# Transformer block: adaptive modulation, gated mixing, attention, shared and routed experts

A Trainium2 kernel in raw Bass, and a series of changes to it. Each change is traced through the code, then its result is given.

The kernel runs one transformer block on 512 tokens: modulation vectors, a spatially gated branch beside an attention branch, an output projection, then a shared expert and 64 routed experts. Each engine has its own instruction list, and hand-placed semaphores, most of them raised on completion, order the engines. Large products split a float32 operand into a rounded high part (mostly scalar engine; vector engine for `h1hi` and `acthi`) and a low remainder (vector engine and GpSimd), and matmuls accumulate in the eight banks of `ps`. Routed experts run in blocks of 128 gathered rows, with weight slots alternating and the stages of neighbouring blocks overlapped. Results are scattered to `y_rows`, reloaded into `yall`, summed over nine slices, normalized and added to the residual in `xs`.

## The inputs

The reference program's inputs, by name, type and shape:

~~~text
x: float32 [1, 512, 1024]
c: float32 [1, 1024]
w_ada: float32 [1, 1024, 6144]
b_ada: float32 [1, 6144]
g_pre_mix: float32 [1, 1024]
w_in: float32 [1, 1024, 2560]
ln_sgu_g: float32 [1, 512]
ln_sgu_b: float32 [1, 512]
w_spatial: float32 [1, 4, 128, 128]
b_spatial: float32 [1, 4, 128]
g_branch: float32 [1, 1024]
w_out: float32 [1, 1024, 1024]
g_post_mix: float32 [1, 1024]
g_pre_ffn: float32 [1, 1024]
w_router: float32 [1, 1024, 64]
router_bias: float32 [1, 64]
w_gate: float32 [1, 64, 1024, 256]
w_up: float32 [1, 64, 1024, 256]
w_down: float32 [1, 64, 256, 1024]
ws_gate: float32 [1, 1024, 256]
ws_up: float32 [1, 1024, 256]
ws_down: float32 [1, 256, 1024]
g_post_ffn: float32 [1, 1024]
~~~

## The kernel

This version passes the check below. Parts that the changes do not touch are left out, as marked.

~~~python
from contextlib import ExitStack
import concourse.bass as bass
from concourse import mybir
F32 = mybir.dt.float32
F32R = mybir.dt.float32r
BF16 = mybir.dt.bfloat16
I32 = mybir.dt.int32
U32 = mybir.dt.uint32
ALU = mybir.AluOpType
ACT = mybir.ActivationFunctionType
AX_X = mybir.AxisListType.X
P = 128
D = 1024
T = 512
TT = T // P
KD = D // P
KH = KD // 2
WO_RING = 3
DG = 512
GROUPS = 4
HEADS = 8
HD = 64
CHUNK = 64
E = 64
TOPK = 8
EG = 8
EPG = E // EG
TOPG = 4
F = 256
KF = F // P
SCALE_ROUTED = 2.5
EPS = 1e-6
NEG = -1.0e30
CAP = 40.0
BANK = 512
OVER = TOPK * T // P
COLS = E + OVER + 2
VC = 6
BIG_ROW = 1 << 17
POOL_K = 2
def block_kernel(nc, x, c, w_ada, b_ada, g_pre_mix, w_in, ln_sgu_g, ln_sgu_b, w_spatial, b_spatial,
                 g_branch, w_out, g_post_mix, g_pre_ffn, w_router, router_bias, w_gate, w_up,
                 w_down, ws_gate, ws_up, ws_down, g_post_ffn, out):
    with ExitStack() as ctx:
        def sem(name):
            return ctx.enter_context(nc.semaphore(name))
        base = 16512
        def at(name, shape, dt, off):
            return nc.alloc_sbuf_tensor_at(name, shape, dt, offset=base + off)
        KB = 1024
# ... lines 51 to 179 left out
        ps = ctx.enter_context(nc.psum_tensor("ps", [P, 8 * BANK], F32))
        def bank(b, n=1):
            return ps[:, b * BANK:(b + n) * BANK]
        h_rows = nc.dram_tensor("h_rows", [T, D], F32, kind="Internal").ap()
        y_rows = nc.dram_tensor("y_rows", [9 * T, D], F32, kind="Internal").ap()
# ... lines 185 to 218 left out
        h1_dve = sem("h1_dve")
        wsp_tr = sem("wsp_tr")
        wsp_ok = sem("wsp_ok")
        proj_mm = sem("proj_mm")
        proj_ev = sem("proj_ev")
# ... lines 224 to 252 left out
        ssg_ok = sem("ssg_ok")
        sact_ok = sem("sact_ok")
        sat_tr = sem("sat_tr")
        sat_ev = sem("sat_ev")
# ... lines 257 to 278 left out
        gathered = sem("gathered")
        ht_tr = sem("ht_tr")
        hthi_ok = sem("hthi_ok")
        htlo_ok = sem("htlo_ok")
        gu_mm = sem("gu_mm")
        silu_ok = sem("silu_ok")
        act_ok = sem("act_ok")
        at_tr = sem("at_tr")
        acthi_ok = sem("acthi_ok")
        actlo_ok = sem("actlo_ok")
        dn_mm = sem("dn_mm")
        y_ok = sem("y_ok")
        idxs_ok = sem("idxs_ok")
        scattered = sem("scattered")
        v_loop = sem("v_loop")
        y_in = [sem(f"y_in{t}") for t in range(TT)]
        ysum_ok = sem("ysum_ok")
        out_ok = sem("out_ok")
        out_done = sem("out_done")
        ada_v = w_ada.rearrange("(p k) n -> p k n", k=KD)
        win_v = w_in.rearrange("(p k) n -> p k n", k=KD)
        wo_v = w_out.rearrange("(k p) n -> p k n", p=P)
        wg_v = w_gate.rearrange("e (p k) f -> e p (k f)", k=KD)
        wu_v = w_up.rearrange("e (p k) f -> e p (k f)", k=KD)
        wd_v = w_down.rearrange("e (p k) n -> e p (k n)", k=KF)
        y_v = y_rows.rearrange("(r t p) n -> t p r n", r=9, p=P)
        SC1, SH1, GA1, SC2, SH2, GA2 = 1, 0, 2, 4, 3, 5
        def ada_slot(n):
            slots = [m % 3 if m < 9 else m % 2 for m in range(n + 1)]
            same = [m for m in range(n + 1) if slots[m] == slots[n]]
            return slots[n], len(same), same[-2] if len(same) > 1 else None
        CHUNKS = [SC1, SH1, GA1, SC2, SH2, GA2]
        COLG = [DG, 0, 2 * DG, 2 * DG + 512, 2 * DG + 1024]
        PIECES = 2 * len(COLG)
        H1_BANK = [0, 1, 2, 3, 4, 5, 6, 4]
        H2_BANK = [6, 2, 0, 4]
        SH_BANK = [3, 0, 1, 3]
        ZOFF = {3: 0, 2: 512, 0: 896, 1: 1024}
        ZW = {t: P * (t + 1) for t in range(TT)}
        AOFF = {j: ZOFF[TT - 1 - j] for j in range(TT)}
        AW = {j: T - P * j for j in range(TT)}
        ST_X, ST_VS, ST_V, ST_G, ST_S, ST_O = range(6)
        def part(tile, slot, piece, c0, c1):
            if isinstance(slot, int):
                return tile[:, slot, piece, c0:c1]
            return tile[:, bass.ds(slot, 1), piece, c0:c1].rearrange("p s f -> p (s f)")
        def pair_out(ac, A, ct):
            ac.wait_ge(o_mm, 2 * ct + 2)
            if ct >= 1:
                ac.wait_ge(ss_mm, ct)
            A(sq[:, :], bank(6), ACT.Square)
            A(mixhi[1][:, ct, :], bank(6), ACT.Copy, scale=gb[:, 4 + ct:5 + ct]).then_inc(o_ev, 1)
        block = ctx.enter_context(nc.Block())
        @block.sync
        def _(sp):
            sp.dma_start(c_col[:, :], c.rearrange("(p k) -> p k", k=KD)).then_inc(c_in, 16)
            for n in range(4 * len(CHUNKS)):
# ... lines 336 to 339 left out
                slot, _, before = ada_slot(n)
                if before is not None:
                    sp.wait_ge(ada_used, before + 1)
                if n == 16:
# ... lines 344 to 357 left out
            def load_piece(e, slot, sems, p_):
                sp.dma_start(raw[:, slot, p_, :], (wg_v, wu_v, wd_v)[p_][bass.ds(e, 1)].rearrange("e p f -> p (e f)"))\
                  .then_inc(sems[p_], 16)
# ... lines 361 to 364 left out
            def freed(n):
                sp.wait_ge(lo_dve, n)
                sp.wait_ge(lo_pool, n)
# ... lines 368 to 388 left out
                    load(i * 2 + s, s, w_in_sem[s], lambda p_: freed(i * 6 + (3 * s - 5 + p_)))
            sp.wait_ge(over_ok, 1)
            n = sp.value_load(nover[0:1, 0:1], min_val=0, max_val=OVER)
            with sp.If(n > 0):
                with sp.Fori(0, n) as j:
                    e = sp.value_load(eid[0:1, bass.ds(j, 1)], min_val=0, max_val=E - 1)
                    load(e, 0, wx_in, lambda p_: freed(j * 3 + (3 * (E - 1) + 1 + p_)))
            sp.wait_ge(scattered, n * 16 + 16 * E)
            for t in range(TT):
                if t == 0:
                    sp.wait_ge(ysh_out[0], 16 * TT // 2)
                    sp.wait_ge(ysh_out[1], 16 * TT // 2)
                sp.dma_start(yall[:, t], y_v[t]).then_inc(y_in[t], 16)
            for t in range(TT):
                sp.wait_ge(out_ok, t + 1)
                sp.dma_start(out[t * P:(t + 1) * P, :], xs[:, t, :]).then_inc(out_done, 16)
            sp.wait_ge(out_done, 16 * TT)
        @block.gpsimd
        def _(gp):
            step = [0]
            def then(ins):
                step[0] += 1
                ins.then_inc(pool_step, 1)
                gp.wait_ge(pool_step, step[0])
            last_row, last_routed = gp.to_reg(T - 1), gp.to_reg(TOPK * T - 1)
            def pick(tile, op, fill, pattern, mult, base_=0):
                return gp.affine_select(out=tile, in_=tile, compare_op=op, fill=fill, base=base_,
                                        pattern=pattern, channel_multiplier=mult)
            gp.memset(ones[:, :], 1.0)
# ... lines 418 to 452 left out
            for j in range(2 * KD):
                gp.wait_ge(wohi_ok, j + 1)
                cols = slice((j % 2) * 512, (j % 2 + 1) * 512)
                gp.tensor_tensor(wolo[:, j // 2, cols], woraw[:, j % WO_RING], wohi[:, j // 2, cols].bitcast(F32),
                                 ALU.subtract).then_inc(wolo_ok, 1)
            gp.wait_ge(o_mm, HEADS)
            gp.wait_ge(a_ok, HEADS)
            gp.dma_start(wsgu[:, 0], ws_gate.rearrange("(p k) f -> p k f", k=KD)).then_inc(wsgu_in, 16)
            gp.dma_start(wsgu[:, 1], ws_up.rearrange("(p k) f -> p k f", k=KD)).then_inc(wsgu_in, 16)
# ... lines 462 to 478 left out
            def scatter(b):
                gp.wait_ge(y_ok, b + 1)
                gp.wait_ge(idxs_ok, b + 1)
                gp.sem_inc(scatter_go, 1)
                gp.indirect_dma_start(out=y_rows, out_offset=bass.IndirectOffsetOnAxis(ap=idxs[:, 0:1], axis=0),
                                      in_=ysb[:, :], in_offset=None,
                                      bounds_check=last_routed, oob_is_err=False).then_inc(scattered, 16)
            def low_raw(b, wslot, rslot, piece):
                gp.wait_ge(hi_ok, b * 3 + (piece + 1))
                c0 = 2048 - POOL_K * 256
                gp.tensor_tensor(part(wlo, wslot, piece, c0, 2048), raw[:, rslot, piece, c0:2048],
                                 part(whi, wslot, piece, c0, 2048).bitcast(F32), ALU.subtract)\
                  .then_inc(lo_pool, 1)
            def one(b, wslot, rslot, first):
                low_raw(b, wslot, rslot, 0)
                low_raw(b, wslot, rslot, 1)
                gather(b + 1)
                low_raw(b, wslot, rslot, 2)
                if first != 0 and first != 1:
                    scatter(b - 2)
# ... lines 499 to 502 left out
            for p_ in range(3):
                gp.wait_ge(hi_ok, p_ + 1)
                gp.tensor_tensor(part(wlo, 0, p_, 0, 2048), raw[:, 0, p_, :],
                                 part(whi, 0, p_, 0, 2048).bitcast(F32), ALU.subtract).then_inc(lo_pool, 1)
            gp.wait_ge(idx_ok, 1)
            gp.indirect_dma_start(out=hg[:, :, :].rearrange("p k q -> p (k q)"), out_offset=None,
# ... lines 509 to 521 left out
                    gp.tensor_copy(vtab[:, :, bass.ds(j + E, 1), :].rearrange("p t b v -> p t (b v)"),
                                   vtab[:, :, bass.ds(e, 1), :].rearrange("p t b v -> p t (b v)"))
            gp.sem_inc(fill_ok, 1)
            one(3, 1, 1, 2)
            with gp.Fori(2, E // 2) as i:
                for s in range(2):
                    one(i * 2 + s, s, s, 2)
            with gp.If(n > 0):
                with gp.Fori(E, n + E) as b:
                    one(b, b % 2, 0, 2)
            scatter(n + (E - 2))
            scatter(n + (E - 1))
        @block.scalar
        def _(ac):
            A = nc.scalar.activation
            step = [0]
            def then(ins):
                step[0] += 1
                ins.then_inc(a_step, 1)
                ac.wait_ge(a_step, step[0])
            def load(dst, src):
                ac.dma_start(dst, src).then_inc(vec_in, 16)
            def load_row(dst, src):
                ac.dma_start(dst, src).then_inc(row_in, 16)
            load(bsc[:, :], b_ada[SC1 * D:(SC1 + 1) * D].rearrange("(p k) -> p k", k=KD))
# ... lines 547 to 565 left out
            for t in range(TT):
                A(z1[:, t].rearrange("p k q -> p q k"), xs[:, t, :].rearrange("p (q k) -> p q k", k=KD),
                  ACT.Copy, scale=rs[:, ST_X, t:t + 1]).then_inc(z_ok, 1)
            def piece_high(i):
                ac.wait_ge(win_in[i % 2], 16 * (i // 2 + 1))
                if i >= 2:
                    ac.wait_ge(proj_mm, 4 * (i - 1))
                A(wphi[:, i % 2], wraw[:, i % 2], ACT.Copy).then_inc(wphi_ok, 1)
            ac.wait_ge(ab_ok, 1)
            for k in range(KD):
# ... lines 576 to 582 left out
            def evacuate(g):
                for m in range(4):
# ... lines 585 to 590 left out
                    elif g == 2:
                        ins = A(qt[:, m, :], src, ACT.Copy, scale=HD ** -0.5)
                    elif g == 3:
                        ins = A(kt[:, m, :], src, ACT.Copy)
                    else:
                        ins = A(vv[:, m, :], src, ACT.Copy)
                    ins.then_inc(proj_ev, 1)
            def gated_out(k):
                ac.wait_ge(og_tr, k + 1)
                A(mixhi[0][:, k, :], bank(4 + k % 2), ACT.Copy, scale=gb[:, k:k + 1]).then_inc(og_ev, 1)
            piece_high(1)
            piece_high(2)
# ... lines 603 to 636 left out
            for h in range(HEADS + 1):
# ... lines 638 to 643 left out
                if h >= 1:
                    g = h - 1
                    ac.wait_ge(att_tr, g + 1)
                    if g >= 2:
                        ac.wait_ge(o_mm, g - 1)
                    A(at_sb[:, g % 2, :], ps[:, 3 * BANK:3 * BANK + 1280], ACT.Copy).then_inc(a_ok, 1)
                if h < HEADS:
                    for n in (2 * h, 2 * h + 1):
                        ac.wait_ge(wo_in[n % WO_RING], 16 * (n // WO_RING + 1))
                        A(wohi[:, n // 2, (n % 2) * 512:(n % 2 + 1) * 512], woraw[:, n % WO_RING], ACT.Copy)\
                            .then_inc(wohi_ok, 1)
                if h >= 3 and h % 2 == 1:
# ... lines 656 to 658 left out
            def shared_silu(t):
                ac.wait_ge(sgu_mm, t + 1)
                if t >= 1:
                    ac.wait_ge(sact_ok, t)
                A(sg[:, :], bank(SH_BANK[t])[:, 0:F], ACT.Silu).then_inc(ssg_ok, 1)
            def shared_evac(t):
                ac.wait_ge(sat_tr, t + 1)
                if t >= 2:
                    ac.wait_ge(sdn_mm, t - 1)
                A(sht[:, t % 2], bank(6)[:, 0:F].rearrange("p (k q) -> p k q", k=KF), ACT.Copy)\
                    .then_inc(sat_ev, 1)
            def shared_rows(t):
                ac.wait_ge(sdn_mm, t + 1)
                if t >= 2:
                    ac.wait_ge(ysh_out[t % 2], 16)
                A(ysh[t % 2][:, :], bank(4, 2), ACT.Copy).then_inc(sdn_ev, 1)
            def high(b, wslot, rslot, piece, landed):
                ac.wait_ge(*landed)
                A(part(whi, wslot, piece, 0, 2048), raw[:, rslot, piece, :], ACT.Copy).then_inc(hi_ok, 1)
            def branch_g(t):
                ac.wait_ge(wo_mm, t + 1)
# ... lines 680 to 684 left out
                b0 = (t % 2) * 4
                A(o_sb[:, t % 2, :], bank(b0, 2), ACT.Copy, scale=rs[:, ST_G, t:t + 1]).then_inc(wo_a, 1)
            def squares_s(t):
                ac.wait_ge(wo_o, t + 1)
                A(junk[:, :], o_sb[:, t % 2, :], ACT.Square, accum_out=stat[:, ST_S, t:t + 1]).then_inc(sumsq, 1)
            def squares_o(t):
                ac.wait_ge(wo_x, t + 1)
                A(junk[:, :], xs[:, t, :], ACT.Square, accum_out=stat[:, ST_O, t:t + 1]).then_inc(sumsq, 1)
            def rows_out(t):
                ac.wait_ge(h2_tr, t + 1)
                A(h2t[:, :, t * P:(t + 1) * P], bank(H2_BANK[t], 2).rearrange("p (k q) -> p k q", k=KD), ACT.Copy)\
                    .then_inc(h2_ev, 1)
            for t in range(TT):
# ... lines 698 to 711 left out
            shared_silu(0)
            high(0, 0, 0, 0, (w_in_sem[0][0], 16))
            rows_out(TT - 1)
            ac.wait_ge(lg_mm, 1)
            A(scores[:, :, :], ps[:, 2 * BANK:2 * BANK + TT * E].rearrange("p (t e) -> p t e", t=TT),
              ACT.Sigmoid).then_inc(sig_ok, 1)
            high(0, 0, 0, 1, (w_in_sem[0][1], 16))
            shared_evac(0)
            shared_silu(1)
            shared_rows(0)
            shared_evac(1)
            high(0, 0, 0, 2, (w_in_sem[0][2], 16))
            shared_silu(2)
            shared_rows(1)
            shared_evac(2)
            shared_silu(3)
            shared_rows(2)
            shared_evac(3)
            ac.wait_ge(ht_tr, 1)
            A(hthi[:, :, :], bank(0, 2).rearrange("p (k q) -> p k q", k=KD), ACT.Copy).then_inc(hthi_ok, 1)
            shared_rows(3)
            def silu(b):
                ac.wait_ge(gu_mm, b + 1)
                A(sg[:, :], bank(2)[:, 0:F], ACT.Silu).then_inc(silu_ok, 1)
            def ht_high(b):
                ac.wait_ge(ht_tr, b + 1)
                A(hthi[:, :, :], bank(0, 2).rearrange("p (k q) -> p k q", k=KD), ACT.Copy).then_inc(hthi_ok, 1)
            def y_out(b):
                ac.wait_ge(scattered, b * 16)
                A(ysb[:, :], bank(4, 2), ACT.Copy).then_inc(y_ok, 1)
            def one(b, wslot, rslot, landed, first):
                high(b, wslot, rslot, 0, landed[0])
                high(b, wslot, rslot, 1, landed[1])
                if first == 1:
                    ac.wait_ge(gu_mm, b)
                    A(sg[:, :], bank(2)[:, 0:F], ACT.Silu).then_inc(silu_ok, 1)
                else:
                    silu(b - 1)
                ht_high(b)
                if first >= 2:
                    ac.wait_ge(dn_mm, b - 1)
                high(b, wslot, rslot, 2, landed[2])
                if first == 2:
                    A(ysb[:, :], bank(4, 2), ACT.Copy).then_inc(y_ok, 1)
                if first > 2:
                    y_out(b - 2)
# ... lines 758 to 775 left out
            for t in range(TT):
                ac.wait_ge(ysum_ok, t + 1)
                A(junk[:, :], yall[:, t, 0, :], ACT.Square, accum_out=stat[:, ST_S, t:t + 1]).then_inc(sumsq, 1)
                take_root(ST_S, t, t + 1)
        @block.tensor
        def _(pe):
            mm = pe.matmul
            def transpose(o, i):
                return pe.transpose(o, i, ident[:, :])
# ... lines 785 to 829 left out
            def mix(g):
                if g >= 2:
                    pe.wait_ge(og_ok, g - 1)
                mm(bank(4 + g % 2), wspt[:, g, :], v_sb[:, :, g * P:(g + 1) * P], start=True, stop=True)\
                    .then_inc(mixed_mm, 1)
            def gated_tr(k):
# ... lines 836 to 843 left out
            pe.wait_ge(vec_in, 16 * 6)
            for g in range(GROUPS):
                ins = transpose(bank(4)[:, g * P:(g + 1) * P], wsp[:, g, :])
            ins.then_inc(wsp_tr, 1)
            project(2)
            project(3)
# ... lines 850 to 852 left out
            modulation_row(3)
            pe.wait_ge(wsp_ok, 1)
            pe.wait_ge(vn_ok, 1)
            mix(0)
# ... lines 857 to 861 left out
            modulation_row(4)
            pe.wait_ge(og_ok, GROUPS)
            gated_tr(0)
            gated_tr(1)
# ... lines 866 to 873 left out
            def scores_mm(h):
                r0, ct = HD * (h % 2), h // 2
                if h >= 1:
                    pe.wait_ge(beta_ok, 2 * h)
                for t in (3, 2, 0, 1):
                    mm(ps[:, ZOFF[t]:ZOFF[t] + ZW[t]], qt[r0:r0 + HD, ct, t * P:(t + 1) * P],
                       kt[r0:r0 + HD, ct, 0:ZW[t]], start=(t != 0), stop=True, skip_group_check=True)
                for t in (3, 2, 0, 1):
                    o = ZOFF[t] + P * t
                    ins = mm(ps[:, o:o + P], identb[:, :], negmask[:, :], start=False, stop=True,
                             skip_group_check=True)
                ins.then_inc(z_mm, 1)
            def weights_tr(h):
                pe.wait_ge(att_ok, h + 1)
                if h >= 1:
                    pe.wait_ge(a_ok, h)
                for t in range(TT):
                    for j in range(t + 1):
                        o = 3 * BANK + AOFF[j] + P * (t - j)
                        i = ZOFF[t] + P * j
                        ins = transpose(ps[:, o:o + P], beta[:, h % 2, i:i + P])
                ins.then_inc(att_tr, 1)
            def values_mm(h):
                r0, ct = HD * (h % 2), h // 2
                pe.wait_ge(a_ok, h + 1)
                if h % 2 == 0 and h >= 2:
                    pe.wait_ge(o_lo, ct)
                for j in range(TT):
                    ins = mm(bank(6)[r0:r0 + HD, j * P:T], vv[:, j, h * HD:(h + 1) * HD],
                             at_sb[:, h % 2, AOFF[j]:AOFF[j] + AW[j]], start=(j == 0), stop=(j == TT - 1),
                             skip_group_check=True)
                ins.then_inc(o_mm, 1)
            def squares_mm(ct):
                pe.wait_ge(o_ev, ct + 1)
                for t in range(TT):
                    ins = mm(ps[:, 7 * BANK + 4 * t + ct:7 * BANK + 4 * t + ct + 1], sq[:, t * P:(t + 1) * P],
                             ones[:, 0:1], start=True, stop=True)
                ins.then_inc(ss_mm, 1)
            for h in range(HEADS + 2):
                if h < HEADS:
                    scores_mm(h)
                if h >= 2:
                    values_mm(h - 2)
                if 1 <= h <= HEADS:
                    weights_tr(h - 1)
                if h >= 4 and h % 2 == 0:
                    squares_mm((h - 4) // 2)
            squares_mm(3)
            def out_proj(t):
                b0 = (t % 2) * 4
                if t == 0:
                    pe.wait_ge(wolo_ok, 2 * KD)
                    pe.wait_ge(o_lo, 4)
                if t == 1:
                    pe.wait_ge(rs_sb_ok, 1)
                if t >= 2:
                    pe.wait_ge(wo_o, t - 1)
# ... lines 931 to 940 left out
            def h2_transposes(t):
                pe.wait_ge(h2_ok, t + 1)
                pe.wait_ge(wo_o, (2, 3, 3, 4)[t])
                for k in range(KD):
                    ins = transpose(ps[:, H2_BANK[t] * BANK + k * P:H2_BANK[t] * BANK + (k + 1) * P],
                                    h2p[:, t % 2, k, :])
                ins.then_inc(h2_tr, 1)
            def router(t):
                pe.wait_ge(h2_ev, t + 1)
                for k in range(KD):
                    ins = mm(ps[:, 2 * BANK + t * E:2 * BANK + (t + 1) * E], h2t[:, k, t * P:(t + 1) * P],
                             wr[:, k, :], start=(k == 0), stop=(k == KD - 1))
                if t == TT - 1:
                    ins.then_inc(lg_mm, 1)
            def shared_up(t):
                if t == 3:
                    pe.wait_ge(sact_ok, 1)
                for k in range(KD):
                    ins = mm(bank(SH_BANK[t]), h2t[:, k, t * P:(t + 1) * P], wsgu[:, :, k, :],
                             start=(k == 0), stop=(k == KD - 1))
                ins.then_inc(sgu_mm, 1)
            def shared_tr(t):
                pe.wait_ge(sact_ok, t + 1)
                if t == 0:
                    pe.wait_ge(h2_ok, TT)
                for k in range(KF):
                    ins = transpose(bank(6)[:, k * P:(k + 1) * P], act_s[:, k, :])
                ins.then_inc(sat_tr, 1)
            def shared_down(t):
                pe.wait_ge(sat_ev, t + 1)
                if t >= 1:
                    pe.wait_ge(sdn_ev, t)
                for hf in range(2):
                    for k in range(KF):
                        ins = mm(bank(4 + hf), sht[:, t % 2, k, :], wsd[:, k, hf * 512:(hf + 1) * 512],
                                 start=(k == 0), stop=(k == KF - 1))
                ins.then_inc(sdn_mm, 1)
            def positions():
                pe.wait_ge(sel_ok, 1)
                for t in range(TT):
                    for t2 in range(t + 1):
                        ins = mm(ps[:, 7 * BANK + t * E:7 * BANK + (t + 1) * E], (ustrb if t2 == t else onesb)[:, :],
                                 selb[:, t2, :], start=(t2 == 0), stop=(t2 == t))
                ins.then_inc(cnt_mm, 1)
            def indices(b):
                pe.wait_ge(onehot_ok, b + 1)
                for t in range(TT):
                    ins = mm(ps[:, 7 * BANK:7 * BANK + VC], s_onehot[:, t, :], vcur[:, t, :],
                             start=(t == 0), stop=(t == TT - 1))
                ins.then_inc(idx_mm, 1)
            def rows_in(b):
                pe.wait_ge(gathered, b * 16 + 16)
                for k in range(KD):
                    ins = transpose(ps[:, k * P:(k + 1) * P], hg[:, k, :])
                ins.then_inc(ht_tr, 1)
            def wpart(tile, slot, lo, n_, k):
                if n_ == 2:
                    v = tile[:, slot, 0:2, k * F:(k + 1) * F] if isinstance(slot, int) else \
                        tile[:, bass.ds(slot, 1), 0:2, k * F:(k + 1) * F].rearrange("p s g f -> p (s g) f")
                    return v
                return part(tile, slot, 2, k * 512, (k + 1) * 512)
            def gate_up(b, slot):
                pe.wait_ge(lo_dve, b * 3 + 2)
                pe.wait_ge(lo_pool, b * 3 + 2)
                pe.wait_ge(htlo_ok, b + 1)
                for k in range(KD):
                    hi, lo = wpart(whi, slot, 0, 2, k), wpart(wlo, slot, 0, 2, k)
                    mm(bank(2), hthi[:, k, :], hi, start=(k == 0), stop=False)
                    mm(bank(2), hthi[:, k, :], lo, start=False, stop=False)
                    ins = mm(bank(2), htlo[:, k, :], hi, start=False, stop=(k == KD - 1))
                ins.then_inc(gu_mm, 1)
            def down(b, slot, first=False):
# ... lines 1013 to 1017 left out
                for k in range(KF):
                    for st, w in ((acthi, whi), (acthi, wlo), (actlo, whi)):
                        for hf in range(2):
                            ins = mm(bank(4 + hf), st[:, k, :], wpart(w, slot, 2, 1, 2 * k + hf),
                                     start=(k == 0 and st is acthi and w is whi),
                                     stop=(k == KF - 1 and st is actlo))
                ins.then_inc(dn_mm, 1)
            def acts_tr(b):
# ... lines 1026 to 1029 left out
            def one(b, slot, prev, first):
                gate_up(b, slot)
                rows_in(b + 1)
                if first >= 1:
                    down(b - 1, prev, first == 1)
                indices(b + 2)
                acts_tr(b)
            out_proj(0)
# ... lines 1038 to 1044 left out
            pe.wait_ge(wsgu_in, 32)
            shared_up(0)
            pe.wait_ge(wr_in, 16)
            router(0)
            router(1)
            router(2)
            h2_transposes(3)
            router(3)
            shared_tr(0)
            shared_up(1)
            pe.wait_ge(wsd_in, 16)
            shared_down(0)
            shared_tr(1)
            shared_up(2)
            positions()
            shared_down(1)
            shared_tr(2)
            indices(0)
            shared_up(3)
            indices(1)
            shared_down(2)
            shared_tr(3)
            rows_in(0)
            shared_down(3)
            for t in range(TT):
                ins = mm(ps[0:E, 6 * BANK:6 * BANK + 1], selb[:, t, :], onesb[:, 0:1],
                         start=(t == 0), stop=(t == TT - 1))
            ins.then_inc(count_mm, 1)
            one(0, 0, 1, 0)
            pe.wait_ge(ext_ok, 1)
            mm(ps[0:E, 6 * BANK + 1:6 * BANK + 2], ustrb[0:E, 0:E], extb[:, :], start=True, stop=True)
            mm(ps[0:1, 6 * BANK + 2:6 * BANK + 3], extb[:, :], onesb[0:E, 0:1], start=True, stop=True)\
                .then_inc(start_mm, 1)
            one(1, 1, 0, 1)
            pe.wait_ge(selx_ok, 1)
# ... lines 1080 to 1092 left out
        def _(v):
            V = nc.vector
            step = [0]
            def then(ins):
                step[0] += 1
                ins.then_inc(v_step, 1)
                v.wait_ge(v_step, step[0])
            sums = [0]
            vars_ = [0]
            def factor(st, width, c0=0, c1=TT, src=None, wait=True):
                if wait:
                    sums[0] += 1
                    v.wait_ge(sumsq, sums[0])
                vv_, rr, r = var[:, st, c0:c1], root[:, st, c0:c1], rs[:, st, c0:c1]
                V.tensor_scalar(vv_, stat[:, st, c0:c1] if src is None else src, 1.0 / width, EPS,
                                ALU.mult, ALU.add).then_inc(var_ok, 1)
                vars_[0] += 1
                v.wait_ge(root_ok, vars_[0])
                then(V.reciprocal(r, rr))
                then(V.tensor_tensor(nt[:, c0:c1], r, r, ALU.mult))
                then(V.tensor_tensor(nt[:, c0:c1], nt[:, c0:c1], vv_, ALU.mult))
                then(V.tensor_scalar(nt[:, c0:c1], nt[:, c0:c1], -0.5, 1.5, ALU.mult, ALU.add))
                then(V.tensor_tensor(r, r, nt[:, c0:c1], ALU.mult))
            v.wait_ge(sc_ok, 1)
            def weigh_piece(n):
                ch, q = n // 4, n % 4
                if q == 0 and ch >= 2:
                    v.wait_ge(mod_mm, ch - 1)
                slot, count, _ = ada_slot(n)
                v.wait_ge(ada_in[slot], 16 * count)
                for r in range(2):
                    k = 2 * q + r
                    src = ada[slot][:, r, :]
                    if k == 0:
                        ins = V.tensor_scalar(acc[:, ch % 2, :], src, sc_col[:, 0:1], None, ALU.mult)
                    else:
                        ins = V.scalar_tensor_tensor(out=acc[:, ch % 2, :], in0=src, scalar=sc_col[:, k:k + 1],
                                                     in1=acc[:, ch % 2, :], op0=ALU.mult, op1=ALU.add)
                    if r == 0:
                        then(ins)
                    else:
                        ins.then_inc(ada_used, 1)
                        v.wait_ge(ada_used, n + 1)
                if q == 3:
                    v.sem_inc(acc_ok, 1)
# ... lines 1138 to 1141 left out
            def gated_low(k):
                v.wait_ge(og_ev, k + 1)
                low_out(0, k, bank(4 + k % 2)).then_inc(og_lo, 1)
            for n in range(8):
                weigh_piece(n)
                if n == 2:
                    factor(ST_X, D)
# ... lines 1149 to 1157 left out
            def piece_low(i):
                v.wait_ge(wphi_ok, i + 1)
                V.tensor_tensor(wplo[:, i % 2, 0:KH // 2], wraw[:, i % 2, 0:KH // 2],
                                wphi[:, i % 2, 0:KH // 2].bitcast(F32), ALU.subtract).then_inc(wplo_dve, 1)
# ... lines 1162 to 1168 left out
            def mod_row(ch, dst, gain, plus_one):
                v.wait_ge(mod_mm, ch + 1)
                if plus_one:
                    ins = V.scalar_tensor_tensor(out=dst[:, :], in0=bank(6, 2), scalar=1.0, in1=dst[:, :],
                                                 op0=ALU.add, op1=ALU.add)
                else:
                    ins = V.tensor_tensor(dst[:, :], bank(6, 2), dst[:, :], ALU.add)
                if gain:
                    then(ins)
                    v.wait_ge(grow_in, 16 * gain)
                    ins = V.tensor_tensor(dst[:, :], dst[:, :], grow[:, :], ALU.mult)
                ins.then_inc(row_ok, 1)
# ... lines 1181 to 1187 left out
            for i in range(2, PIECES):
# ... lines 1189 to 1200 left out
                        ins = V.tensor_scalar(v_sb[:, t, :], v_sb[:, t, :], nt[:, t:t + 1], None, ALU.add)
                    ins.then_inc(vmean_ok, 1)
                if i == 7:
                    gate(0)
                    gate(1)
                if i == 8:
                    gate(2)
                    gate(3)
                if i == 9:
                    gated_low(0)
                    gated_low(1)
                piece_low(i)
                weigh_piece(2 * i + 4)
                weigh_piece(2 * i + 5)
                if i == 3:
                    v.wait_ge(wsp_tr, 1)
                    then(V.tensor_copy(wspt[:, :, :], bank(4).rearrange("p (g q) -> p g q", g=GROUPS)))
                    V.memset(wspt[CHUNK:P, :, 0:CHUNK], 0.0).then_inc(wsp_ok, 1)
                if i == 4:
                    factor(ST_V, DG)
                    for t in range(TT):
                        then(V.scalar_tensor_tensor(out=v_sb[:, t, :], in0=v_sb[:, t, :],
                                                    scalar=rs[:, ST_V, t:t + 1], in1=lng[:, :],
                                                    op0=ALU.mult, op1=ALU.mult))
                        ins = V.tensor_tensor(v_sb[:, t, :], v_sb[:, t, :], lnb[:, :], ALU.add)
                        ins.then_inc(vn_ok, 1) if t == TT - 1 else then(ins)
            gated_low(2)
            gated_low(3)
            mod_row(5, ga2, 3, False)
            factor(ST_G, DG)
            v.sem_inc(rs_g_ok, 1)
            def pair_low(ct):
                v.wait_ge(o_ev, ct + 1)
                low_out(1, ct, bank(6)).then_inc(o_lo, 1)
            v.wait_ge(restart_ok, 1)
            for h in range(HEADS):
                v.wait_ge(beta_ok, 2 * h + 2)
                then(V.tensor_tensor_scan(rest[:, h % 2, ::-1], rest[:, h % 2, ::-1], restart[:, ::-1], 1.0,
                                          ALU.mult, ALU.max))
# ... lines 1240 to 1278 left out
            second_norm(TT - 1)
            def shared_act(t):
                v.wait_ge(ssg_ok, t + 1)
                if t >= 1:
                    v.wait_ge(sat_tr, t)
                V.tensor_tensor(act_s[:, :, :].rearrange("p k q -> p q k"),
                                bank(SH_BANK[t])[:, F:2 * F].rearrange("p (q k) -> p q k", k=KF),
                                sg[:, :].rearrange("p (q k) -> p q k", k=KF), ALU.mult).then_inc(sact_ok, 1)
            v.sem_inc(lo_dve, 3)
            shared_act(0)
            v.wait_ge(sig_ok, 1)
            then(V.tensor_tensor(biased[:, :, :], scores[:, :, :],
# ... lines 1291 to 1348 left out
            def over_count():
                v.wait_ge(count_mm, 1)
                cnt = ps[0:E, 6 * BANK:6 * BANK + 1]
                then(V.tensor_scalar(ext[:, 0:1], cnt, 128.5, None, ALU.is_gt))
                for lim in (256.5, 384.5):
                    then(V.scalar_tensor_tensor(out=ext[:, 0:1], in0=cnt, scalar=lim, in1=ext[:, 0:1],
                                                op0=ALU.is_gt, op1=ALU.add))
                V.tensor_copy(extb[:, :], ext[:, 0:1]).then_inc(ext_ok, 1)
# ... lines 1357 to 1371 left out
            PER = 6
            def col(tile, b, *rest):
                if isinstance(b, int):
                    return tile[:, b:b + 1]
                return tile[:, bass.ds(b, 1)]
            def onehot(b):
                src = vtab[:, :, b, :] if isinstance(b, int) else \
                    vtab[:, :, bass.ds(b, 1), :].rearrange("p t b v -> p t (b v)")
                V.tensor_copy(vcur[:, :, :], src)
                for t in range(TT):
                    pcol = posb[:, t, b:b + 1] if isinstance(b, int) else posb[:, t, bass.ds(b, 1)]
                    ins = V.tensor_scalar(s_onehot[:, t, :], iotab[:, :], pcol, None, ALU.is_equal)
                ins.then_inc(onehot_ok, 1)
            def tables(b):
                v.wait_ge(idx_mm, b + 1)
                k = [0]
                def chained(ins):
                    k[0] += 1
                    ins.then_inc(v_loop, 1)
                    v.wait_ge(v_loop, b * PER + k[0])
                chained(V.tensor_reduce(pair[:, :], ps[:, 7 * BANK:7 * BANK + VC].rearrange("p (a c) -> p a c", a=2),
                                        AX_X, ALU.add))
                chained(V.tensor_scalar(inval[:, :], pair[:, 0:1], 0.0, float(BIG_ROW), ALU.is_equal, ALU.mult))
                chained(V.scalar_tensor_tensor(out=desti[:, :], in0=pair[:, 0:1], scalar=-1.0, in1=inval[:, :],
                                               op0=ALU.add, op1=ALU.add))
                chained(V.tensor_copy(col(gater, b), pair[:, 1:2]))
                chained(V.tensor_copy(col(destr, b), desti[:, :]))
                chained(V.tensor_scalar(idxg[:, :], desti[:, :], (BIG_ROW >> 1) | (T - 1), None, ALU.bitwise_and))
                assert k[0] == PER
                v.sem_inc(idx_ok, 1)
            def low(b, wslot, rslot, piece):
                v.wait_ge(hi_ok, b * 3 + (piece + 1))
                c1 = 2048 - POOL_K * 256
                V.tensor_tensor(part(wlo, wslot, piece, 0, c1), raw[:, rslot, piece, 0:c1],
                                part(whi, wslot, piece, 0, c1).bitcast(F32), ALU.subtract).then_inc(lo_dve, 1)
            def times_up(b):
                v.wait_ge(silu_ok, b + 1)
# ... lines 1409 to 1412 left out
            def ht_low(b):
                v.wait_ge(hthi_ok, b + 1)
                V.tensor_tensor(htlo[:, :, :], bank(0, 2).rearrange("p (k q) -> p k q", k=KD),
                                hthi[:, :, :].bitcast(F32), ALU.subtract).then_inc(htlo_ok, 1)
            def acts_split(b):
                v.wait_ge(at_tr, b + 1)
# ... lines 1419 to 1422 left out
            def rows_of(b):
                if not (isinstance(b, int) and b == 0):
                    v.wait_ge(scattered, b * 16)
                V.tensor_copy(idxs[:, :], col(destr, b)).then_inc(idxs_ok, 1)
            def one(b, wslot, rslot, first):
                if first >= 1:
                    low(b, wslot, rslot, 0)
                    low(b, wslot, rslot, 1)
                    times_up(b - 1)
                ht_low(b)
                tables(b + 1)
                onehot(b + 2)
                if first >= 1:
                    low(b, wslot, rslot, 2)
                    acts_split(b - 1)
                if first >= 2:
                    rows_of(b - 2)
            onehot(0)
            for s in range(2):
                v.wait_ge(h2_out[s], 16 * TT // 2)
            shared_act(2)
            tables(0)
            onehot(1)
            shared_act(3)
            one(0, 0, 0, 0)
            over_count()
            one(1, 1, 1, 1)
            over_select()
            one(2, 0, 0, 2)
            over_tables()
            one(3, 1, 1, 2)
            v.wait_ge(fill_ok, 1)
            with v.Fori(2, E // 2) as i:
                for s in range(2):
                    one(i * 2 + s, s, s, 2)
            n = v.value_load(nover[0:1, 0:1], min_val=0, max_val=OVER)
            with v.If(n > 0):
                with v.Fori(E, n + E) as b:
                    one(b, b % 2, 0, 2)
            times_up(n + (E - 1))
            acts_split(n + (E - 1))
            rows_of(n + (E - 2))
            rows_of(n + (E - 1))
            for t in range(TT):
                v.wait_ge(y_in[t], 16)
                for r in range(1, 9):
                    ins = V.tensor_tensor(yall[:, t, 0, :], yall[:, t, 0, :], yall[:, t, r, :], ALU.add)
                    ins.then_inc(ysum_ok, 1) if r == 8 else then(ins)
                factor(ST_S, D, t, t + 1)
                then(V.scalar_tensor_tensor(out=yall[:, t, 0, :], in0=yall[:, t, 0, :], scalar=rs[:, ST_S, t:t + 1],
                                            in1=ga2[:, :], op0=ALU.mult, op1=ALU.mult))
                V.tensor_tensor(xs[:, t, :], xs[:, t, :], yall[:, t, 0, :], ALU.add).then_inc(out_ok, 1)
_INS = ['x', 'c', 'w_ada', 'b_ada', 'g_pre_mix', 'w_in', 'ln_sgu_g', 'ln_sgu_b', 'w_spatial', 'b_spatial',
        'g_branch', 'w_out', 'g_post_mix', 'g_pre_ffn', 'w_router', 'router_bias', 'w_gate', 'w_up',
        'w_down', 'ws_gate', 'ws_up', 'ws_down', 'g_post_ffn']
def kernel(**inputs):
    import numpy as _np
    import concourse.bacc as _bacc
# ... lines 1481 to 1484 left out
    for name in _INS:
# ... lines 1486 to 1488 left out
        args.append(nc.dram_tensor(f"in_{name}_dram", a.shape, _mybir.dt.from_np(a.dtype),
                                   kind="ExternalInput").ap())
    args.append(nc.dram_tensor("out_0_dram", (T, D), _mybir.dt.float32, kind="ExternalOutput").ap())
# ... lines 1492 to 1495 left out
~~~

## The check

Each version is built for the chip and then run in the instruction-level simulator with its race detector on. The run must end, and the outputs must be finite and agree with the reference within bounds. A version can fail by a data race (a PSUM bank conflict among them), a semaphore race, a deadlock, NaN or inf, wrong values, a read of memory that it has not written, or a refusal by the build. The simulator fills memory that was never written with NaN and refuses most reads of bytes that still belong to an earlier tile.

## Change 1, to the kernel above

This one passes the check and is taken as given; a later change starts from it.

~~~diff
--- before.py
+++ after.py
@@ -291,7 +291,8 @@
         idxs_ok = sem("idxs_ok")
         scattered = sem("scattered")
         v_loop = sem("v_loop")
-        y_in = [sem(f"y_in{t}") for t in range(TT)]
+        y_in = [sem(f"y_in{t}_{g}") for t in range(TT) for g in range(3)]
+        ypool_ok = sem("ypool_ok")
         ysum_ok = sem("ysum_ok")
         out_ok = sem("out_ok")
         out_done = sem("out_done")
~~~

## Change 2, on top of change 1

~~~diff
--- before.py
+++ after.py
@@ -313,13 +313,15 @@
         PIECES = 2 * len(COLG)
         H1_BANK = [0, 1, 2, 3, 4, 5, 6, 4]
         H2_BANK = [6, 2, 0, 4]
-        SH_BANK = [3, 0, 1, 3]
+        SH_BANK = [3, 1, 3, 3]
         ZOFF = {3: 0, 2: 512, 0: 896, 1: 1024}
         ZW = {t: P * (t + 1) for t in range(TT)}
         AOFF = {j: ZOFF[TT - 1 - j] for j in range(TT)}
         AW = {j: T - P * j for j in range(TT)}
         ST_X, ST_VS, ST_V, ST_G, ST_S, ST_O = range(6)
         def part(tile, slot, piece, c0, c1):
+            if tile is whi:
+                piece = (1, 2, 0)[piece]
             if isinstance(slot, int):
                 return tile[:, slot, piece, c0:c1]
             return tile[:, bass.ds(slot, 1), piece, c0:c1].rearrange("p s f -> p (s f)")
~~~

The change sets SH_BANK to [3, 1, 3, 3] and makes part map the piece index of whi through (1, 2, 0). Two things are to be checked: whether shared_up(3) writes bank 3 only after shared_silu(2) and shared_act(2) have read it, and whether every reader of whi, wpart's two-piece slice in gate_up included, addresses the pieces where high stored those weights.

With the new list, t = 0, 2 and 3 use bank 3. `shared_tr(2)` stands between `shared_up(2)` and `shared_up(3)` and runs `pe.wait_ge(sact_ok, t + 1)`, a wait for 3. That count comes from `shared_act(2)`, which itself waited for `ssg_ok` 3 from `shared_silu(2)`. Both reads of bank 3 end before `shared_up(3)` writes it.

`high` stores through `part`, so in `whi` gate weights go to piece 1, up weights to piece 2 and down weights to piece 0. `low` and `low_raw` also use `part`. `gate_up` calls `wpart(whi, slot, 0, 2, k)`, whose `n_ == 2` branch slices `0:2` directly: the down and gate weights.

For block 1, `gate_up` waits for `lo_dve` 5, `lo_pool` 5 and `htlo_ok` 2. These reach back to `hi_ok` 5 and to `ht_high(1)`. The scalar engine's `one` issues `high(b, wslot, rslot, 2, landed[2])` after `ht_high(b)`, and that call now writes piece 0. Nothing orders this write before the matmul's read. Block 0 also multiplies wrong weights, but in order, and values are compared only after the run.

Verdict: it fails with a data race.

Result: the version failed with a data race.

~~~text
RaceCondition: Single-core race (core 0)
READ(whi_50) without proper synchronization with prior op WRITE(whi_50) which is Activation instruction #171, but this READ is only synchronized with Activation instructions through #170.
Prior Instruction I-1194 : ACT Activation wait:S[w_in12]>=16 out=[dt.float32r@whi_50_set+6144:[[12288, 128], [1, 2048]]] in=[dt.float32@raw_49_set+10240:[[12288, 128], [1, 2048]], 0, 1, 0] func=ActivationFunctionType.Copy  update:S[hi_ok]++1
Current Instruction I-2657 :  PE Matmult wait:S[htlo_ok]>=2 out=[dt.float32@ps_set+1024:[[4096, 128], [1, 512]]] in=[dt.float32r@whi_50_set+6144:[[12288, 128], [2048, 2], [1, 256]], dt.float32r@hthi_90_set:[[1024, 128], [1, 128]]] start_tensor_calc=True stop_tensor_calc=False tile_size=(128, 128) tile_position=(0, 0) 
~~~

## Change 3, to the kernel above

~~~diff
--- before.py
+++ after.py
@@ -953,8 +953,6 @@
                 if t == TT - 1:
                     ins.then_inc(lg_mm, 1)
             def shared_up(t):
-                if t == 3:
-                    pe.wait_ge(sact_ok, 1)
                 for k in range(KD):
                     ins = mm(bank(SH_BANK[t]), h2t[:, k, t * P:(t + 1) * P], wsgu[:, :, k, :],
                              start=(k == 0), stop=(k == KD - 1))
~~~

The change removes the wait on sact_ok that the tensor engine made in shared_up before its matmuls for t == 3. Two things are to be checked: whether another wait earlier in the tensor engine's order ensures that shared_act(0) has read bank 3 before shared_up(3) writes it, and whether that same wait also covers shared_silu(0)'s read of bank 3.

`SH_BANK` is `[3, 0, 1, 3]`, so `shared_up(0)` and `shared_up(3)` write the same bank. `shared_act(0)` reads columns F to 2F of bank 3 and carries `.then_inc(sact_ok, 1)`, which fires when that read is complete. Between the two matmul groups the tensor engine runs `shared_tr(0)`, `shared_tr(1)` and `shared_tr(2)`, each opening with `pe.wait_ge(sact_ok, t + 1)`: waits for 1, 2 and 3. The matmuls of `shared_up(3)` follow all three in program order, so the removed wait for 1 asked for a count already required by `shared_tr(0)`.

`shared_silu(0)` reads columns 0 to F of bank 3 and raises `ssg_ok` on completion. `shared_act(0)` begins with `v.wait_ge(ssg_ok, t + 1)`, a wait for 1, before its own instruction is issued. The first increment of `sact_ok` therefore comes after both reads, and the wait in `shared_tr(0)` covers the scalar read too. The removed line raised no semaphore, so every other count stays as it was.

Verdict: it passes the check.

Result: the version passed the check.

## Change 4, to the kernel above

~~~diff
--- before.py
+++ after.py
@@ -1224,6 +1224,12 @@
                                                     op0=ALU.mult, op1=ALU.mult))
                         ins = V.tensor_tensor(v_sb[:, t, :], v_sb[:, t, :], lnb[:, :], ALU.add)
                         ins.then_inc(vn_ok, 1) if t == TT - 1 else then(ins)
+                weigh_piece(2 * i + 4)
+                weigh_piece(2 * i + 5)
+                if i == 3:
+                    v.wait_ge(wsp_tr, 1)
+                    then(V.tensor_copy(wspt[:, :, :], bank(4).rearrange("p (g q) -> p g q", g=GROUPS)))
+                    V.memset(wspt[CHUNK:P, :, 0:CHUNK], 0.0).then_inc(wsp_ok, 1)
             gated_low(2)
             gated_low(3)
             mod_row(5, ga2, 3, False)
~~~

The change inserts two weigh_piece calls and the i == 3 copy into wspt after the i == 4 block, beside those following piece_low(i). Two things are to be checked: whether each ada piece enters acc exactly once, with ada_used and acc_ok counting accordingly, and whether bank 4 holds the transposed wsp whenever wspt is written and wsp_ok rises only when wspt is final.

The inserted lines sit inside `for i in range(2, PIECES):`, and the earlier pair of calls remains. Trip 2 therefore runs `weigh_piece` for n = 8, 9, 8, 9. After the first 9, `ada_used` stands at 10. `ada_slot` gives slot 1 to pieces 1, 4, 7, 9 and 11, so the sync engine's load of piece 11 has `before` equal to 9 and waits for `ada_used` 10. It is now free to overwrite `ada[1]`.

The repeated `weigh_piece(9)` waits for `ada_in[1]` at 16 * 4 = 64, a count the original load of piece 9 already reached. It then reads `ada[1]` while piece 11 lands there, whose completion would take the count to 80. No wait separates the two.

`acc` is wrong as well: the second n = 8 merely restarts the sum, but in trip 3 pieces 10 and 11 are each added twice, with `acc_ok` raised twice. The doubled `wspt` copy belongs to trip 3, and `mix(0)`, which writes bank 4 and reads `wspt`, also waits for `vn_ok` from trip 4. The race over `ada[1]` arises first, in trip 2.

Verdict: it fails with a data race.

Result: the version failed with a data race.

~~~text
RaceCondition: Single-core race (core 0)
READ(ada1_54) without proper synchronization with prior op WRITE(ada1_54) that updates ada_in1 to 80, but this READ only waited on ada_in1 >= 64. The prior op is SDMA packets on HWDGE queue of SP (qSPDynamicHW) engines 0,1,2,3,4,5,6,7,8,9,10,11,12,13,14,15 (#16 on engine 0).
Prior Instruction I-198 :  SP DMACopy wait:S[ada_used]>=10 out=[dt.float32@ada1_54_set:[[2048, 128], [1024, 2], [1, 1024]]] in=[dt.float32@in_w_ada_dram_set+38912:[[49152, 128], [6144, 2], [1, 1024]]] queue=qSPDynamicHW mode=Copy oob_is_err=True cce_op=AluOpType.bypass single_packet=False ant_dge_precooked=True  update:S[ada_in1]+=16
[cut]
~~~
